# A change to a kernel

A Trainium2 kernel in raw Bass. Each change is traced through the code before it is run; then its result is given, and at the end why.

## The inputs

From the reference program:

~~~python
D_MODEL = 1024
BATCH = 1
SEQ = 512
DEPTH = 2
CHUNK = 64
N_META = 16
Q_BLOCK = 128
N_MIXERS = 3
NEG_INF = -1e30
REL_BUCKETS = 32
REL_MAX_DIST = 128
REL_HEADS = 16
D_FF = 2816
A_HEADS = 8
A_HD = 64
A_VD = 2 * A_HD
B_HEADS = 16
B_Q_RANK = 256
B_KV_RANK = 256
B_VD = 64
IDX_HEADS = 8
IDX_DIM = 64
TOPK_MAX = 256
C_Q_HEADS = 16
C_KV_HEADS = 2
C_GROUP = C_Q_HEADS // C_KV_HEADS
C_HD = 64
WINDOW = 128
WINDOW_CHUNKS = -(-WINDOW // CHUNK)
C_BEHIND = WINDOW_CHUNKS * CHUNK
DEPTH_2 = 1
HEAD_DIM = 64
ATTN_PATTERNS = ((128, 1), (512, 4), (2048, 16))
N_PATTERNS = 3
HEADS_PER_PATTERN = 4
N_ATTN_HEADS = N_PATTERNS * HEADS_PER_PATTERN
ATTN_WIDTH = N_ATTN_HEADS * HEAD_DIM
ATTN_OUT_WIDTH = HEADS_PER_PATTERN * HEAD_DIM
N_KEYS = ATTN_PATTERNS[0][0] // ATTN_PATTERNS[0][1] + 1
REL_MAX_DIST_2 = 2048
SSM_GROUP = 16
SSM_STATE = 64
SSM_WIDTH = 512
SSM_GROUPS = SSM_WIDTH // SSM_GROUP
DT_MIN = 1e-3
DT_MAX = 1e-1
MEM_LEN = 256
XATTN_HEADS = 4
XATTN_HEAD_DIM = 128
def setup_inputs(seed=0):
    out = dict(first_inputs(seed))
    for name, value in second_inputs(seed + 1).items():
        if name != "x":
            out[name + "_2"] = value
    return out
def setup_inputs(seed=0):
    import zlib
    import numpy as np
    out = dict(_drawn_inputs(seed))
    spreads = {}
    factors = {'a_lambda': 3.415,
     'b_q_norm': 8.0,
     'ffn1_norm_2': 8.0,
     'mix_norm_2': 8.0,
     'ssm_a_re_2': 64.0,
     'ssm_a_im_2': 35.472,
     'ssm_log_dt_2': 41.12,
     'ssm_b_re_2': 52.808,
     'ssm_b_im_2': 50.616,
     'ssm_c_re_2': 51.896,
     'ssm_c_im_2': 50.04,
     'mem_norm_2': 8.0,
     'ffn2_norm_2': 24.288,
     'final_norm_2': 7.944,
     'rel_table_2': 3.618}
    for name, (base, spread) in spreads.items():
        noise = np.random.default_rng([zlib.crc32(name.encode()), seed]).standard_normal(out[name].shape)
        drawn = base * np.exp(spread * noise) if base else spread * noise
        out[name] = __import__('jax').numpy.asarray(drawn.astype(out[name].dtype))
    for name, factor in factors.items():
        out[name] = (out[name] * factor).astype(out[name].dtype)
    return out
~~~

## The kernel

This version passes the check below. Parts that the changes do not touch are left out, as marked.

~~~python
import math
from contextlib import ExitStack
import numpy as np
import concourse.bass as bass
from concourse import mybir
F32 = mybir.dt.float32
F32R = mybir.dt.float32r
I32 = mybir.dt.int32
ALU = mybir.AluOpType
ACT = mybir.ActivationFunctionType
AX = mybir.AxisListType
P = 128
D = 1024
KC = D // P
META = 16
SEQ = 512
TOK = META + SEQ
# ... lines 18 to 21 left out
BUCKETS = 32
QT = SEQ // P
A_HEADS = 8
# ... lines 25 to 38 left out
BIAS_LEN = TOK + P - 1
D0, D1 = 2 * SEQ - 1, 2 * P - 1
DIL_LEN = D0 + 2 * D1
FFN_SEMS = (
    "w0 w1 f0 f1 f2 f3 f4 f5 rounded split x_hi x_lo squared sq_on summed rooted up_mm up_free up_gate "
    "up_silu up_prod g_hi g_lo dn_mm dn_h")
STAGE_SEMS = {
    "c_": (
        "loaded filled vec_mm vec_ev zeroed moved"),
    "fa_": FFN_SEMS,
    "a_": (
# ... lines 50 to 56 stand in the diff
    "bl_": (
        "there_g there_i there_cq there_kv there_q sq_a sq_d summed rooted normed idx_mm cq_mm kv_mm took "
        "gained kidx_sum q_sums kv_sum kidx_root q_mean q_root kv_root weighed kidx_on ckv_on qidx_mm"),
    "l_": (
        "q_mm q_ev squared added_sq ssq_mm i_mm relued i_added v_mm v_ev u_mean u_root scored logits expd "
# ... lines 62 to 64 left out
    "s_": (
        "c_in w0 w1 w2 w3 rounded split x_hi x_lo sq_a summed rooted normed chunk_mm u_ready b_wid c_wid b_turned "
        "c_turned b_taken c_taken shape tn0 tn1 rotated bu_mm scanned y_mm y_pre gated"),
    "d_": (
        "c_bd c_mem w0 w1 w2 w3 rounded split m_hi m_lo m_sq m_part m_mm m_root m_on proj_mm ev_a "
# ... lines 70 to 80 left out
def build(nc, x_t, meta_t, mem_t, bias_onehot, dil_onehot, rel_bias, dil_table, gains, wi, wo, w_out,
# ... lines 82 to 84 left out
    with top:
        def sb(ctx, name, shape, dt=F32):
            return ctx.enter_context(nc.sbuf_tensor(name, shape, dt))
# ... lines 88 to 96 left out
        def sems(ctx, tag):
            hold, got = armed.pop(tag)
            ctx.callback(hold.close)
            return got
# ... lines 101 to 104 left out
        acc = top.enter_context(nc.psum_tensor("acc", [P, 8, 512], F32))
        h = sb(top, "h", [P, KC, TOK])
        ident = sb(top, "ident", [P, P])
# ... lines 108 to 131 left out
        with ExitStack() as st:
# ... lines 133 to 138 left out
            loaded, filled, vec_mm, vec_ev, zeroed, moved = sems(st, "c_")
# ... lines 140 to 199 left out
        def ffn_stage(tag, at, n, parts, following, beside=(), ahead=None):
            pieces = split_tokens(n)
# ... lines 202 to 204 left out
            UP, DN = KC * 2 * P, HF * P
            LOADS, SLOT_LOADS = FC + 2 * KC, HF + KC
            FIRST = (4, 2)
            EXTRA = sum(FIRST) - 2
            last_part = len(parts) - 1
            with ExitStack() as st:
                xh = sb(st, tag + "xh", [P, KC, n], F32R)
                xl = sb(st, tag + "xl", [P, KC, n], F32R)
# ... lines 213 to 215 left out
                wh = sb(st, tag + "wh", [P, 2, UP], F32R)
                wl = sb(st, tag + "wl", [P, 2, UP], F32R)
# ... lines 218 to 242 left out
                with nc.Block() as block:
# ... lines 244 to 362 left out
                    def _(act):
# ... lines 364 to 379 left out
                        def root(p):
                            act.wait_ge(summed, 1 + p + 1)
                            act.activation(folded(rstd[:, :], n), acc[:, up_base(p, 1) + 2:up_base(p, 1) + 2 + np_, 0:wide],
                                           ACT.Sqrt, scale=1.0 / D, bias=eps_t[:, :]).then_inc(rooted, 1)
# ... lines 384 to 434 left out
                    def _(dve):
                        def split_weights(b, n_, done):
                            dve.wait_ge(rounded, done)
                            dve.tensor_tensor(wl[:, b, 0:n_], raw[:, b, 0:n_], wh[:, b, 0:n_].bitcast(F32),
                                              ALU.subtract).then_inc(split, 1)
# ... lines 440 to 494 left out
                        for p in range(len(parts)):
                            dve.wait_ge(rooted, 1 + p + 1)
# ... lines 497 to 533 left out
        BIAS0 = META + (QT - 1) * P
# ... lines 535 to 538 left out
        def diff_stage():
            REAL = range(1, QT + 1)
            HD3, CH = 3 * A_HEADS, KC * P
            NW = HD3 + KC
            RING = 4
            with ExitStack() as st:
                xh = sb(st, "a_xh", [P, KC, TOK], F32R)
                xl = sb(st, "a_xl", [P, KC, TOK], F32R)
                raw = sb(st, "a_raw", [P, RING, CH])
                wh = sb(st, "a_wh", [P, RING, CH], F32R)
                wl = sb(st, "a_wl", [P, RING, CH], F32R)
# ... lines 550 to 554 left out
                vm = sb(st, "a_vm", [META, A_HEADS, P])
# ... lines 556 to 561 left out
                qkm = sb(st, "a_qkm", [P, 2, A_HEADS, META])
                lgm = sb(st, "a_lgm", [META, 2, A_HEADS, META])
                pdm = sb(st, "a_pdm", [META, A_HEADS * META])
                mxm = sb(st, "a_mxm", [META, 2, A_HEADS])
                rm = sb(st, "a_rm", [META, 2, A_HEADS])
                ptmm = sb(st, "a_ptmm", [META, A_HEADS * META])
                om = sb(st, "a_om", [P, 2, A_HEADS * META])
# ... lines 569 to 574 left out
                lam_dot = sb(st, "a_lam_dot", [P, 2])
                lam_exp = sb(st, "a_lam_exp", [P, 2])
                nlam = sb(st, "a_nlam", [P, 1])
                g_qk = sb(st, "a_g_qk", [P, 2])
                g_sub = sb(st, "a_g_sub", [P, 1])
# ... lines 580 to 592 stand in the diff
                    return 4 * n + t
                def bias_at(t):
                    return BIAS0 - t * P + P - META
                with nc.Block() as block:
                    @block.sync
                    def _(sp):
                        def weights(c):
                            if c < HD3:
                                src = a_qkv[c // 3].rearrange("p (k s n) -> p k s n", k=KC, s=3)[:, :, c % 3, :]
                                to = raw[:, c % RING, :].rearrange("p (k n) -> p k n", k=KC)
                            else:
                                src, to = w_out[0, c - HD3], raw[:, c % RING, :]
# ... lines 605 to 612 left out
                        for c in range(RING, NW):
# ... lines 614 to 617 left out
                    def _(pool):
                        def split_weights(c):
                            pool.wait_ge(rounded, 1 + c + 1)
                            pool.tensor_tensor(wl[:, c % RING, :], raw[:, c % RING, :],
                                               wh[:, c % RING, :].bitcast(F32), ALU.subtract).then_inc(split, 1)
                        for c in range(2):
                            split_weights(c)
                        for k in range(1, KC, 2):
# ... lines 626 to 632 stand in the diff
                    def _(pe):
                        def product(c, b, to, first=False):
                            a, n = pieces[b]
                            for k in range(KC):
                                if first:
                                    pe.wait_ge((x_lo_d, x_lo_p)[k % 2], 1 + k // 2 + 1)
                                ks = slice(k * P, k * P + P)
                                for x, part in ((wh, xh), (wh, xl), (wl, xh)):
                                    last = pe.matmul(to, x[:, c % RING, ks], part[:, k, a:a + n],
                                                     start=k == 0 and x is wh and part is xh,
                                                     stop=k == KC - 1 and x is wl)
                            return last
                        def projected(n, s, halves=(0, 1)):
                            c = 3 * n + s
                            pe.wait_ge(split, 1 + c + 1)
                            for b in halves:
                                last = product(c, b, acc[:, b, 0:wide], first=c == 0 and b == 0)
                            if halves[-1] == 1:
                                last.then_inc(proj_mm, 1)
                        def sums(n):
                            pe.wait_ge(ev_q, 1 + 2 * n + 2)
                            if n >= 2:
                                pe.wait_ge(o_sq, 1 + n - 1)
                                pe.wait_ge(o_root, 1 + n - 1)
                            for s in range(2):
                                pe.matmul(acc[:, N_BANK + s, :], ones64[:, :], sq[:, s, META:], start=True, stop=True)
                            pe.matmul(acc[:, O_BANK, 256:256 + 2 * META], ones64[:, :], sq[:, :, 0:META],
                                      start=True, stop=True).then_inc(summed, 1)
                        def turn_values(n):
                            pe.wait_ge(ev_v, 1 + n + 1)
                            pe.transpose(acc[0:META, 1, 0:P], vt[:, 0:META], ident[:, :])
                            for j in range(QT):
                                last = pe.transpose(acc[:, 0, j * P:(j + 1) * P],
                                                    vt[:, META + j * P:META + (j + 1) * P], ident[:, :])
                            last.then_inc(v_turn, 1)
                        def scores(n, t):
# ... lines 669 to 671 left out
                            def one(m, to, at, first, end):
                                ms = slice(64 * m, 64 * m + 64)
# ... lines 674 to 681 left out
                        def turn(n, t):
                            s = t % 2
                            pe.wait_ge(weighed, 1 + step(n, t))
                            if n or t > 1:
                                pe.wait_ge(pt_there, 1 + step(n, t) - 1)
# ... lines 687 to 692 left out
                        def outputs(n):
                            pe.wait_ge(pt_there, 1 + step(n, QT))
                            pe.matmul(acc[:, O_BANK, :], vm[:, n, :], ptm[:, :], start=True, stop=False)
                            for j in range(QT):
                                last = pe.matmul(acc[:, O_BANK, j * P:], v[:, n % 2, j * P:(j + 1) * P],
                                                 pt[:, j, j * P:], start=False, stop=j == QT - 1)
                            last.then_inc(pv_mm, 1)
                        def out_sum(n):
                            pe.wait_ge(o_sq, 1 + n + 1)
                            pe.wait_ge(rooted, 1 + min(n + 2, A_HEADS))
                            pe.matmul(acc[:, N_BANK, :], ones[:, :], ow[:, 0, META:], start=True,
                                      stop=True).then_inc(o_sum, 1)
                        pe.wait_ge(sq_a, 2)
                        for b, (a, n) in enumerate(pieces):
                            last = pe.matmul(acc[:, 2 + b, 0:n], ones[:, :], sq[:, 0, a:a + n], start=False, stop=True)
                        last.then_inc(nsum, 1)
                        projected(0, 0)
                        pe.wait_ge(ev_q, 1 + 1)
                        projected(0, 1)
# ... lines 712 to 797 stand in the diff
                        def round_weights(c):
                            act.wait_ge(there[c % RING], 1 + 16 * (c // RING + 1))
                            act.activation(wh[:, c % RING, :], raw[:, c % RING, :], ACT.Copy).then_inc(rounded, 1)
                        def take_product(n, s):
                            c = 3 * n + s
                            act.wait_ge(proj_mm, 1 + c + 1)
                            src = acc[:, 0:2, 0:wide]
                            if s < 2:
                                if n:
                                    act.wait_ge(qk_on, 1 + n)
                                act.activation(folded(sq[:, s, :], TOK), src, ACT.Square)
                                act.activation(folded(qk[:, n % 2, s, :], TOK), src, ACT.Copy).then_inc(ev_q, 1)
# ... lines 810 to 813 left out
                        def root(n):
                            act.wait_ge(summed, 1 + n + 1)
                            act.activation(sq[:, :, META:], acc[:, N_BANK:N_BANK + 2, :], ACT.Sqrt, scale=1.0 / 64, bias=eps_t[:, :])
                            act.activation(sq[:, :, 0:META], acc[:, O_BANK, 256:256 + 2 * META].rearrange(
                                "p (s t) -> p s t", s=2), ACT.Sqrt, scale=1.0 / 64, bias=eps_t[:, :]).then_inc(rooted, 1)
                        def natural_values(n):
                            act.wait_ge(v_turn, 1 + n + 1)
                            act.activation(vm[:, n, :], acc[0:META, 1, 0:P], ACT.Copy)
                            act.activation(v[:, n % 2, :], acc[:, 0, :], ACT.Copy).then_inc(v_nat, 1)
                        def exps(n, t):
                            s, keys = t % 2, META + t * P
                            act.wait_ge(logits, 1 + step(n, t))
                            for m in range(2):
                                last = act.activation(lg[:, s, m, 0:keys], lg[:, s, m, 0:keys], ACT.Exp, scale=-1.0,
                                                      bias=nmx[:, s, m:m + 1], accum_out=den[:, s, m:m + 1])
                            last.then_inc(expd, 1)
                        def spread(n, t):
                            act.wait_ge(turned, 1 + step(n, t))
# ... lines 832 to 838 left out
                        def take_output(n):
                            act.wait_ge(pv_mm, 1 + n + 1)
                            if n:
                                act.wait_ge(o_on, 1 + n)
                            act.activation(ow[:, 0, META:], acc[:, O_BANK, :], ACT.Square)
                            act.activation(o[:, n, META:], acc[:, O_BANK, :], ACT.Copy).then_inc(o_sq, 1)
                        def out_root(n):
                            act.wait_ge(o_sum, 1 + n + 1)
                            act.activation(ow[:, 1, META:], acc[:, N_BANK, :], ACT.Sqrt, scale=1.0 / P,
                                           bias=eps_t[:, :]).then_inc(o_root, 1)
                        def round_output(k):
                            act.wait_ge(o_on, 1 + k + 1)
                            act.activation(xh[:, k, META:], o[:, k, META:], ACT.Copy).then_inc(oh, 1)
                        act.activation(sq[:, 0, :], h[:, KC - 1, :], ACT.Square).then_inc(sq_a, 1)
                        act.wait_ge(nsum, 2)
                        act.activation(folded(ow[:, 0, :], TOK), acc[:, 2:4, 0:wide], ACT.Sqrt,
                                       scale=1.0 / D, bias=eps_t[:, :]).then_inc(nroot, 1)
                        round_weights(0)
                        for k in range(KC):
# ... lines 858 to 860 left out
                            act.activation(xh[:, k, :], lg[:, 0, k % 2, :], ACT.Copy).then_inc(x_hi, 1)
                        for c in range(2, RING):
                            round_weights(c)
                        act.wait_ge(c_dot, 2)
                        act.activation(lam_exp[:, :], lam_dot[:, :], ACT.Exp).then_inc(c_exp, 1)
                        take_product(0, 0)
                        take_product(0, 1)
# ... lines 868 to 916 stand in the diff
                                round_weights(HD3 + c + RING)
                    @block.vector
                    def _(dve):
                        def logit(n, t):
# ... lines 921 to 923 left out
                            dve.wait_ge(scored, 1 + step(n, max(t, 2)))
                            for m in range(2):
                                dve.tensor_tensor_reduce(lg[:, s, m, lo:keys], acc[:, S_BANK + m, at0:at0 + keys - lo],
                                                         bias[:, m, n, y0 + lo:y0 + keys], -1.0, 3e38, ALU.add, ALU.min,
# ... lines 928 to 934 left out
                            if t == QT:
                                dve.drain()
                                dve.tensor_tensor(nmx[:, s, :], nmx[:, s, :], nm4[:, :], ALU.min).then_inc(logits, 1)
                            else:
                                dve.drain()
                                dve.sem_inc(logits, 1)
                        def weigh(n, t):
                            s, keys = t % 2, META + t * P
                            dve.wait_ge(expd, 1 + step(n, t))
# ... lines 944 to 946 left out
                            if step(n, t) > 2:
                                dve.wait_ge(turned, 1 + step(n, t) - 2)
# ... lines 949 to 953 left out
                        def norm_heads(n):
                            dve.wait_ge(rooted, 1 + n + 1)
# ... lines 956 to 961 left out
                            dve.tensor_copy(qkm[:, :, n, :], qk[:, n % 2, :, 0:META]).then_inc(qk_on, 1)
                        def norm_output(n):
                            dve.wait_ge(o_root, 1 + n + 1)
                            dve.reciprocal(ow[:, 1, META:], ow[:, 1, META:])
                            dve.drain()
                            dve.scalar_tensor_tensor(o[:, n, META:], o[:, n, META:], g_sub[:, :], ow[:, 1, META:],
                                                     ALU.mult, ALU.mult).then_inc(o_on, 1)
# ... lines 969 to 975 stand in the diff
                        for k in range(KC):
                            if k >= 2:
                                dve.wait_ge((x_lo_d, x_lo_p)[k % 2], 1 + (k - 2) // 2 + 1)
                            dve.scalar_tensor_tensor(lg[:, 0, k % 2, :], h[:, k, :], gain[:, 1, k:k + 1], ow[:, 0, :],
                                                     ALU.mult, ALU.mult).then_inc(normed, 1)
                            if k % 2 == 0:
                                dve.wait_ge(x_hi, 1 + k + 1)
                                dve.tensor_tensor(xl[:, k, :], lg[:, 0, 0, :], xh[:, k, :].bitcast(F32),
                                                  ALU.subtract).then_inc(x_lo_d, 1)
# ... lines 985 to 991 left out
                        dve.scalar_tensor_tensor(nlam[:, :], lam_exp[:, 1:2], -LAMBDA_INIT, lam_exp[:, 0:1],
                                                 ALU.add, ALU.subtract)
                        dve.wait_ge(c_bw, 17)
                        dve.memset(bw[0:CHUNK, :, TOK - CHUNK:TOK], MASKED)
                        dve.drain()
                        norm_heads(0)
# ... lines 998 to 1012 stand in the diff
                                dve.tensor_tensor(lgm[:, :, :, :], lgm[:, :, :, :], mxm[:, :, :].unsqueeze(3).to_broadcast(
                                    [META, 2, A_HEADS, META]), ALU.subtract).then_inc(m_logits, 1)
                            weigh(n, 1)
                            weigh(n, 2)
                            if not ahead:
                                dve.wait_ge(m_expd, 2)
                                dve.tensor_reduce(rm[:, :, :], lgm[:, :, :, :], AX.X, ALU.add)
# ... lines 1020 to 1024 left out
                                dve.tensor_tensor(lgm[:, :, :, :], lgm[:, :, :, :], rm[:, :, :].unsqueeze(3).to_broadcast(
                                    [META, 2, A_HEADS, META]), ALU.mult)
                                dve.drain()
                                dve.tensor_tensor(pdm[:, :], lgm[:, 0, :, :].rearrange("p h t -> p (h t)"),
                                                  lgm[:, 1, :, :].rearrange("p h t -> p (h t)"),
                                                  ALU.add).then_inc(m_weighed, 1)
                            logit(n, 3)
                            weigh(n, 3)
                            logit(n, 4)
# ... lines 1034 to 1052 stand in the diff
                                              folded(h[:, c, :], TOK), ALU.add).then_inc(added, 1)
        IDX_COLS = 4 * SEQ + TOK
        EARLY = IDX_COLS + 4 * TOK + 6 * SEQ + 2 * SEQ + 3 * 2 * RANK
        def early_parts(early):
            at, parts = 0, []
            for cols, shape, names in ((4 * SEQ, "p (c t) -> p c t", {"c": 4}), (TOK, None, {}),
# ... lines 1059 to 1062 left out
                part = early[:, at:at + cols]
                parts.append(part.rearrange(shape, **names) if shape else part)
                at += cols
            return parts
        def dsa_stage():
            with ExitStack() as st:
# ... lines 1069 to 1079 left out
                c_bw, uq0, uq1, uq2, uv_there = sems(st, "b_")
# ... lines 1081 to 1085 left out
        def latents(st, ckv, g_lat, widx, eps_q, uv, bw, c_bw, early, uq_there, uv_there):
# ... lines 1087 to 1099 left out
            (there_g, there_i, there_cq, there_kv, there_q, sq_a, sq_d, summed, rooted, normed, idx_mm, cq_mm,
             kv_mm, took, gained, kidx_sum, q_sums, kv_sum, kidx_root, q_mean, q_root, kv_root, weighed, kidx_on, ckv_on,
             qidx_mm) = sems(st, "bl_")
            pieces = split_tokens(TOK)
# ... lines 1104 to 1108 left out
            with nc.Block() as block:
# ... lines 1110 to 1121 left out
                def _(pe):
# ... lines 1123 to 1152 left out
                    pe.wait_ge(rooted, 2)
# ... lines 1154 to 1246 left out
        def latent_heads(st, ckv, vals, valm, g_lat, widx, eps_q, mb, mix, uv, bw, c_bw, early, uq_there, uv_there):
# ... lines 1248 to 1255 left out
            WIDTHS = [keys for _, _, keys, _ in REAL_TILES]
            LG_HEAD = sum(WIDTHS)
# ... lines 1258 to 1289 left out
            def lg_of(g):
                hd, t = STEPS_[g]
                at = LG_HEAD * (hd % 2) + sum(WIDTHS[:t])
                return early[:, at:at + WIDTHS[t]]
            with nc.Block() as block:
# ... lines 1295 to 1315 left out
                def _(pe):
# ... lines 1317 to 1326 left out
                    def sums(hd):
                        pe.wait_ge(added_sq, 1 + hd + 1)
                        for t in range(NT):
                            last = pe.matmul(acc[:, 7, B_HEADS * t + hd:B_HEADS * t + hd + 1], sq_sum[:, hd % 2, t * P:(t + 1) * P],
                                             ones[:, 0:1], start=True, stop=True)
                        last.then_inc(ssq_mm, 1)
                    def index_scores(n):
                        i, hd, a, b = jobs[n]
                        hs = slice(64 * (hd % 2), 64 * (hd % 2) + 64)
# ... lines 1336 to 1339 left out
                    def values(n):
                        j, half = v_jobs[n]
                        rows, at = (META, 0) if j < 0 else (P, META + j * P)
# ... lines 1343 to 1349 left out
                    def scores(g):
# ... lines 1351 to 1359 left out
                    def turn(g):
# ... lines 1361 to 1373 left out
                    def outputs(hd):
                        u = hd % 2
                        hs = slice(hd * 64, hd * 64 + 64)
                        pe.wait_ge(pt_ready, 1 + NT * (hd + 1))
                        pe.matmul(acc[0:64, O_BANK, :], valm[:, hs], ptm[0:META, u, :], start=True, stop=False)
                        for j in range(QT):
                            last = pe.matmul(acc[0:64, O_BANK, j * P:], vals[:, j, hs], pt[:, u, j, j * P:],
                                             start=False, stop=j == QT - 1)
                        last.then_inc(pv_mm, 1)
# ... lines 1383 to 1416 left out
                def _(act):
# ... lines 1418 to 1442 left out
                    def exps(g):
                        lg = lg_of(g)
                        act.wait_ge(logits, 1 + g + 1)
                        act.activation(lg, lg, ACT.Exp, scale=-1.0, bias=nmx[:, g % 8:g % 8 + 1],
                                       accum_out=den[:, g % 8:g % 8 + 1]).then_inc(expd, 1)
                    def spread(g):
# ... lines 1449 to 1542 left out
        MIX_RING, READY = 4, 3
        def mixer_stage(tables):
            with ExitStack() as st:
# ... lines 1546 to 1548 left out
                with ExitStack() as s1:
                    xn = sb(s1, "m_xn", [P, KC, SEQ])
                    xh = sb(s1, "m_xh", [P, KC, SEQ], F32R)
                    xl = sb(s1, "m_xl", [P, KC, SEQ], F32R)
# ... lines 1553 to 1707 left out
        def scan_stage(st, xn, xh, xl, ring, yg, tables):
            mag, sin_, cos_ = (tables.v[:, n, :] for n in (tables.MAG, tables.SIN, tables.COS))
            (NR, NI, DEN, C_RE, C_IM, T0, T1, T2, T3) = range(9)
            GATES = 3 * KC
            GATE_BANK = (6, 7)
            EARLY = 2
            U = 4
            NW, RING = U + GATES + READY, MIX_RING
            raw, wh, wl = ring
# ... lines 1717 to 1734 left out
            part = work[:, 0:4, :]
# ... lines 1736 to 1742 left out
            with nc.Block() as block:
# ... lines 1744 to 1796 left out
                def _(pe):
                    def product(j, to, first=False):
                        pe.wait_ge(split, 1 + j + 1)
                        for k in range(KC):
                            if first:
                                pe.wait_ge(x_lo, 1 + k + 1)
                            ks = slice(k * P, (k + 1) * P)
# ... lines 1804 to 2000 left out
        def heads_stage(st, xn, xh, xl, ring, yg, at_, xa):
            NEAR, CH, RING, PAIRS = SEQ + 3, KC * P, MIX_RING, SLOTS // 2
            raw, wh, wl = ring
# ... lines 2004 to 2029 left out
            def step(n, c):
                return SLOTS * n + c
# ... lines 2032 to 2068 left out
            with nc.Block() as block:
# ... lines 2070 to 2111 left out
                def _(pe):
                    def product(j, to, hi, lo):
                        for k in range(KC):
                            ks = slice(k * P, k * P + P)
# ... lines 2116 to 2136 left out
                    def turn_values(u):
# ... lines 2138 to 2150 left out
                    def scores(n, c):
# ... lines 2152 to 2162 left out
                    def turn(n, c):
                        s = c % 2
                        pe.wait_ge(weighed, 1 + step(n, c) + 1)
                        if n or c:
                            pe.wait_ge(pt_there, 1 + step(n, c))
                        for j in range(6):
                            last = pe.transpose(acc[:, T_BANK + j // 4, j % 4 * P:(j % 4 + 1) * P],
                                                lg[:, s, j * P:(j + 1) * P], ident[:, :])
                        last.then_inc(turned, 1)
                    def outputs(n, c):
# ... lines 2173 to 2309 left out
                    def exps(n, c):
                        s = c % 2
                        act.wait_ge(logits, 1 + step(n, c) + 1)
                        act.activation(lg[:, s, :], lg[:, s, :], ACT.Exp, scale=-1.0, bias=nmx[:, s:s + 1],
                                       accum_out=den[:, s:s + 1]).then_inc(expd, 1)
                    def spread(n, c):
                        act.wait_ge(turned, 1 + step(n, c) + 1)
                        if n or c:
                            act.wait_ge(pv_mm, 1 + step(n, c))
                        act.activation(pt[:, :, :].rearrange("p j q -> p (j q)"),
                                       acc[:, T_BANK:T_BANK + 2, :].rearrange("p b q -> p (b q)")[:, 0:WIDE],
                                       ACT.Copy).then_inc(pt_there, 1)
# ... lines 2322 to 2500 left out
        def out_stage(yg, at_, xa):
            GROUPS_ = [("yg", 4), ("yg", 4), ("at", 2), ("xa", 4)]
            NG, GLU = len(GROUPS_), 1
            W = sum(n for _, n in GROUPS_) * P
            RING, HELD = 3, 2
            PARTS = {"yg": (yg, 4, 0), "at": (at_, 2, 4), "xa": (xa, 4, 6)}
            with ExitStack() as st:
# ... lines 2508 to 2520 left out
                NW, EXTRA = 2 * KC, NG - 1
# ... lines 2522 to 2743 left out
    bias = one_hot(two_sided_bucket(rel), np.ones(BIAS_LEN, bool), BUCKETS)
# ... lines 2745 to 2796 left out
    st = lambda v: v.reshape(SC, P).T
# ... lines 2798 to 2804 left out
    for hd in range(SLOTS):
# ... lines 2806 to 2841 left out
~~~

## The check

Each version is built for the chip and then run in the instruction-level simulator with its race detector on. The run must end, and the outputs must be finite and agree with the reference within bounds. A version can fail by a data race, a semaphore race, a deadlock, NaN or inf, wrong values, a read of memory that it has not written, or a refusal by the build. The simulator fills memory that was never written with NaN and refuses most reads of bytes that still belong to an earlier tile.

## Change 1, to the kernel above

~~~diff
--- before.py
+++ after.py
@@ -50,7 +50,7 @@
         "c_in c_bw c_dot c_exp c_mask w0 w1 w2 w3 rounded split sq_a sq_d nsum nroot normed x_hi x_lo_d "
         "x_lo_p proj_mm ev_q ev_v summed rooted qk_on v_turn v_nat scored logits expd weighed turned pt_there "
         "pv_mm o_sq o_sum o_root o_on m_scored m_logits m_expd m_weighed m_turned m_pt m_pv m_sq m_sum m_root "
-        "m_on oh ol hm lm added"),
+        "m_on oh ol_p ol_d hm lm added"),
     "fb_": FFN_SEMS,
     "b_": (
         "c_bw uq0 uq1 uq2 uv_there"),
@@ -580,13 +580,16 @@
                 (c_in, c_bw, c_dot, c_exp, c_mask, w0, w1, w2, w3, rounded, split, sq_a, sq_d, nsum, nroot, normed, x_hi,
                  x_lo_d, x_lo_p, proj_mm, ev_q, ev_v, summed, rooted, qk_on, v_turn, v_nat, scored, logits, expd, weighed,
                  turned, pt_there, pv_mm, o_sq, o_sum, o_root, o_on, m_scored, m_logits, m_expd, m_weighed, m_turned,
-                 m_pt, m_pv, m_sq, m_sum, m_root, m_on, oh, ol, hm, lm, added) = sems(st, "a_")
+                 m_pt, m_pv, m_sq, m_sum, m_root, m_on, oh, ol_p, ol_d, hm, lm, added) = sems(st, "a_")
                 there = [w0, w1, w2, w3]
                 pieces = split_tokens(TOK)
                 wide = TOK // 2
                 bias = bw[:, :, :].rearrange("p (m h) c -> p m h c", m=2)
                 META_AT = 400
                 S_BANK, N_BANK, T_BANK, O_BANK = 2, 4, 6, 7
+                LAST_HEAD = A_HEADS - 1
+                BY_POOL = 6
+                M_BANK = (0, 5)
                 def score_at(t):
                     return META + P if t == 2 else 0
                 def step(n, t):
@@ -626,7 +629,13 @@
                             pool.wait_ge(x_hi, 1 + k + 1)
                             pool.tensor_tensor(xl[:, k, :], lg[:, 0, 1, :], xh[:, k, :].bitcast(F32),
                                                ALU.subtract).then_inc(x_lo_p, 1)
-                        for c in range(2, NW):
+                        for c in range(2, HD3 + RING):
+                            split_weights(c)
+                        for k in range(BY_POOL):
+                            pool.wait_ge(oh, 1 + k + 1)
+                            pool.tensor_tensor(xl[:, k, META:], o[:, k, META:], xh[:, k, META:].bitcast(F32),
+                                               ALU.subtract).then_inc(ol_p, 1)
+                        for c in range(HD3 + RING, NW):
                             split_weights(c)
                         arm(pool, "fb_")
                     @block.tensor
@@ -712,86 +721,118 @@
                         sums(0)
                         projected(0, 2)
                         turn_values(0)
-                        for n in range(A_HEADS):
-                            ahead = n + 1 < A_HEADS
-                            if ahead:
-                                pe.wait_ge(v_nat, 1 + n + 1)
-                                projected(n + 1, 0, (0,))
+                        for n in range(LAST_HEAD):
+                            pe.wait_ge(v_nat, 1 + n + 1)
+                            projected(n + 1, 0, (0,))
                             if n:
                                 out_sum(n - 1)
-                            if ahead:
-                                projected(n + 1, 0, (1,))
+                            projected(n + 1, 0, (1,))
                             pe.wait_ge(qk_on, 1 + n + 1)
                             if n:
                                 pe.wait_ge(logits, 1 + step(n - 1, QT))
                             for t in (1, 2):
                                 scores(n, t)
-                            if ahead:
-                                pe.wait_ge(ev_q, 1 + 2 * (n + 1) + 1)
-                                projected(n + 1, 1)
-                            else:
-                                pe.wait_ge(v_nat, 1 + n + 1)
-                                for hd in range(A_HEADS):
-                                    for m in range(2):
-                                        ms = slice(64 * m, 64 * m + 64)
-                                        last = pe.matmul(acc[0:META, m, hd * META:(hd + 1) * META], qkm[ms, 0, hd, :],
-                                                         qkm[ms, 1, hd, :], start=True, stop=True)
-                                last.then_inc(m_scored, 1)
+                            pe.wait_ge(ev_q, 1 + 2 * (n + 1) + 1)
+                            projected(n + 1, 1)
                             turn(n, 1)
                             pe.wait_ge(logits, 1 + step(n, 2))
                             scores(n, 3)
-                            if ahead:
-                                sums(n + 1)
+                            sums(n + 1)
                             turn(n, 2)
                             pe.wait_ge(logits, 1 + step(n, 3))
                             scores(n, 4)
-                            if ahead:
-                                pe.wait_ge(ev_q, 1 + 2 * (n + 1) + 2)
-                                projected(n + 1, 2, (0,))
-                            else:
-                                pe.wait_ge(m_weighed, 2)
-                                for hd in range(A_HEADS):
-                                    hs = slice(hd * META, (hd + 1) * META)
-                                    last = pe.transpose(acc[0:META, 0, hs], pdm[:, hs], ident[0:META, 0:META])
-                                last.then_inc(m_turned, 1)
+                            pe.wait_ge(ev_q, 1 + 2 * (n + 1) + 2)
+                            projected(n + 1, 2, (0,))
                             turn(n, 3)
-                            if ahead:
-                                projected(n + 1, 2, (1,))
-                            else:
-                                pe.wait_ge(m_pt, 2)
-                                for hd in range(A_HEADS):
-                                    hs = slice(hd * META, (hd + 1) * META)
-                                    last = pe.matmul(acc[:, 1, hs], vm[:, hd, :], ptmm[:, hs], start=True, stop=True)
-                                last.then_inc(m_pv, 1)
+                            projected(n + 1, 2, (1,))
                             if n:
                                 pe.wait_ge(o_sq, 1 + n)
-                            if ahead:
-                                pe.wait_ge(rooted, 1 + n + 2)
+                            pe.wait_ge(rooted, 1 + n + 2)
                             turn(n, 4)
-                            if ahead:
-                                turn_values(n + 1)
+                            turn_values(n + 1)
                             outputs(n)
+                        def out_part(c, b, heads):
+                            a, n = pieces[b]
+                            for k in heads:
+                                if k < BY_POOL:
+                                    pe.wait_ge(ol_p, 1 + k + 1)
+                                else:
+                                    pe.wait_ge(ol_d, 1 + k - BY_POOL + 1)
+                                ks = slice(k * P, k * P + P)
+                                for x, part in ((wh, xh), (wh, xl), (wl, xh)):
+                                    last = pe.matmul(acc[:, 2 * (c % 4) + b, 0:n], x[:, (HD3 + c) % RING, ks],
+                                                     part[:, k, a:a + n], start=k == 0 and x is wh and part is xh,
+                                                     stop=k == KC - 1 and x is wl)
+                            return last
+                        n = LAST_HEAD
+                        pe.wait_ge(v_nat, 1 + n + 1)
+                        out_sum(n - 1)
+                        pe.wait_ge(split, 1 + HD3 + 1)
+                        out_part(0, 1, range(0, 2))
+                        pe.wait_ge(qk_on, 1 + n + 1)
+                        pe.wait_ge(logits, 1 + step(n - 1, QT))
+                        for t in (1, 2):
+                            scores(n, t)
+                        for m in range(2):
+                            for hd in range(A_HEADS):
+                                ms = slice(64 * m, 64 * m + 64)
+                                last = pe.matmul(acc[0:META, M_BANK[m], hd * META:(hd + 1) * META], qkm[ms, 0, hd, :],
+                                                 qkm[ms, 1, hd, :], start=True, stop=True)
+                        last.then_inc(m_scored, 1)
+                        out_part(0, 1, range(2, 4))
+                        turn(n, 1)
+                        pe.wait_ge(logits, 1 + step(n, 2))
+                        scores(n, 3)
+                        out_part(0, 1, range(4, BY_POOL))
+                        turn(n, 2)
+                        pe.wait_ge(logits, 1 + step(n, 3))
+                        scores(n, 4)
+                        pe.wait_ge(split, 1 + HD3 + 2 + 1)
+                        pe.wait_ge(m_logits, 2)
+                        out_part(2, 1, range(0, 2))
+                        pe.wait_ge(m_weighed, 2)
+                        for hd in range(A_HEADS):
+                            hs = slice(hd * META, (hd + 1) * META)
+                            last = pe.transpose(acc[0:META, 0, 2 * P + hd * META:2 * P + (hd + 1) * META], pdm[:, hs],
+                                                ident[0:META, 0:META])
+                        last.then_inc(m_turned, 1)
+                        turn(n, 3)
+                        out_part(2, 1, range(2, 4))
+                        pe.wait_ge(m_pt, 2)
+                        for hd in range(A_HEADS):
+                            hs = slice(hd * META, (hd + 1) * META)
+                            last = pe.matmul(acc[:, 0, 3 * P + hd * META:3 * P + (hd + 1) * META], vm[:, hd, :],
+                                             ptmm[:, hs], start=True, stop=True)
+                        last.then_inc(m_pv, 1)
+                        out_part(2, 1, range(4, BY_POOL))
+                        pe.wait_ge(o_sq, 1 + n)
+                        turn(n, 4)
                         pe.wait_ge(m_sq, 2)
                         pe.matmul(acc[:, 0, 0:P], ones[:, :], om[:, 0, :], start=True, stop=True).then_inc(m_sum, 1)
-                        out_sum(A_HEADS - 1)
+                        outputs(n)
+                        pe.wait_ge(logits, 1 + step(n, QT))
+                        out_part(1, 1, range(0, BY_POOL))
+                        out_sum(n)
+                        for c in (0, 2, 1):
+                            out_part(c, 1, (BY_POOL,))
                         pe.wait_ge(hm, 2)
                         pe.wait_ge(lm, 2)
                         pe.wait_ge(m_root, 2)
+                        for c in range(2):
+                            out_part(c, 0, range(0, LAST_HEAD))
+                        for c in range(2):
+                            for b in range(2):
+                                last = out_part(c, b, (LAST_HEAD,))
+                            last.then_inc(proj_mm, 1)
                         pe.wait_ge(o_root, 1 + A_HEADS)
-                        for c in range(KC):
+                        out_part(2, 1, (LAST_HEAD,))
+                        out_part(2, 0, range(KC)).then_inc(proj_mm, 1)
+                        for c in range(3, KC):
                             pe.wait_ge(split, 1 + HD3 + c + 1)
                             if c >= 4:
                                 pe.wait_ge(added, 1 + c - 3)
                             for b in range(2):
-                                a, n = pieces[b]
-                                for k in range(KC):
-                                    if c == 0 and b == 0:
-                                        pe.wait_ge(ol, 1 + k + 1)
-                                    ks = slice(k * P, k * P + P)
-                                    for x, part in ((wh, xh), (wh, xl), (wl, xh)):
-                                        last = pe.matmul(acc[:, 2 * (c % 4) + b, 0:n], x[:, (HD3 + c) % RING, ks],
-                                                         part[:, k, a:a + n], start=k == 0 and x is wh and part is xh,
-                                                         stop=k == KC - 1 and x is wl)
+                                last = out_part(c, b, range(KC))
                             last.then_inc(proj_mm, 1)
                     @block.scalar
                     def _(act):
@@ -868,49 +909,53 @@
                         root(0)
                         take_product(0, 2)
                         natural_values(0)
-                        for n in range(A_HEADS):
-                            ahead = n + 1 < A_HEADS
+                        for n in range(LAST_HEAD):
                             if n:
                                 out_root(n - 1)
-                            if ahead:
-                                take_product(n + 1, 0)
+                            take_product(n + 1, 0)
                             exps(n, 1)
                             exps(n, 2)
-                            if ahead:
-                                take_product(n + 1, 1)
-                            else:
-                                act.wait_ge(m_logits, 2)
-                                act.activation(lgm[:, :, :, :], lgm[:, :, :, :], ACT.Exp).then_inc(m_expd, 1)
+                            take_product(n + 1, 1)
                             spread(n, 1)
                             exps(n, 3)
-                            if ahead:
-                                root(n + 1)
+                            root(n + 1)
                             spread(n, 2)
                             exps(n, 4)
-                            if not ahead:
-                                act.wait_ge(m_turned, 2)
-                                act.activation(ptmm[:, :], acc[0:META, 0, 0:P], ACT.Copy).then_inc(m_pt, 1)
                             spread(n, 3)
-                            if ahead:
-                                take_product(n + 1, 2)
-                            else:
-                                for k in range(A_HEADS - 1):
+                            take_product(n + 1, 2)
+                            spread(n, 4)
+                            natural_values(n + 1)
+                            if n + 1 == LAST_HEAD:
+                                for k in range(BY_POOL):
                                     round_output(k)
-                                act.wait_ge(m_pv, 2)
-                                act.activation(om[:, 0, :], acc[:, 1, 0:P], ACT.Square)
-                                act.activation(o[:, :, 0:META], acc[:, 1, 0:P].rearrange("p (h t) -> p h t", h=A_HEADS),
-                                               ACT.Copy).then_inc(m_sq, 1)
-                            spread(n, 4)
-                            if ahead:
-                                natural_values(n + 1)
                             take_output(n)
+                        n = LAST_HEAD
+                        out_root(n - 1)
+                        exps(n, 1)
+                        exps(n, 2)
+                        act.wait_ge(m_logits, 2)
+                        act.activation(lgm[:, :, :, :], lgm[:, :, :, :], ACT.Exp).then_inc(m_expd, 1)
+                        spread(n, 1)
+                        exps(n, 3)
+                        spread(n, 2)
+                        exps(n, 4)
+                        act.wait_ge(m_turned, 2)
+                        act.activation(ptmm[:, :], acc[0:META, 0, 2 * P:3 * P], ACT.Copy).then_inc(m_pt, 1)
+                        spread(n, 3)
+                        act.wait_ge(m_pv, 2)
+                        act.activation(om[:, 0, :], acc[:, 0, 3 * P:4 * P], ACT.Square)
+                        act.activation(o[:, :, 0:META], acc[:, 0, 3 * P:4 * P].rearrange("p (h t) -> p h t", h=A_HEADS),
+                                       ACT.Copy).then_inc(m_sq, 1)
+                        spread(n, 4)
                         act.wait_ge(m_sum, 2)
                         act.activation(om[:, 1, :], acc[:, 0, 0:P], ACT.Sqrt, scale=1.0 / P,
                                        bias=eps_t[:, :]).then_inc(m_root, 1)
-                        out_root(A_HEADS - 1)
+                        round_output(n - 1)
                         act.wait_ge(m_on, 2)
                         act.activation(xh[:, :, 0:META], o[:, :, 0:META], ACT.Copy).then_inc(hm, 1)
-                        round_output(A_HEADS - 1)
+                        take_output(n)
+                        out_root(n)
+                        round_output(n)
                         for c in range(KC):
                             act.wait_ge(proj_mm, 1 + HD3 + c + 1)
                             if HD3 + c + RING < NW:
@@ -969,7 +1014,7 @@
                         def rest_of_output(k):
                             dve.wait_ge(oh, 1 + k + 1)
                             dve.tensor_tensor(xl[:, k, META:], o[:, k, META:], xh[:, k, META:].bitcast(F32),
-                                              ALU.subtract).then_inc(ol, 1)
+                                              ALU.subtract).then_inc(ol_d, 1)
                         dve.wait_ge(nroot, 2)
                         dve.reciprocal(ow[:, 0, :], ow[:, 0, :])
                         dve.drain()
@@ -998,15 +1043,16 @@
                         dve.wait_ge(x_lo_p, 1 + KC // 2)
                         for n in range(A_HEADS):
                             ahead = n + 1 < A_HEADS
-                            if n:
+                            if n and ahead:
                                 norm_output(n - 1)
                             logit(n, 1)
                             logit(n, 2)
                             if not ahead:
                                 dve.wait_ge(m_scored, 2)
-                                dve.tensor_tensor(lgm[:, :, :, :],
-                                                  acc[0:META, 0:2, 0:P].rearrange("p m (h t) -> p m h t", h=A_HEADS),
-                                                  bias[0:META, :, :, BIAS0:BIAS0 + META], ALU.add)
+                                for m in range(2):
+                                    dve.tensor_tensor(lgm[:, m, :, :],
+                                                      acc[0:META, M_BANK[m], 0:P].rearrange("p (h t) -> p h t", h=A_HEADS),
+                                                      bias[0:META, m, :, BIAS0:BIAS0 + META], ALU.add)
                                 dve.drain()
                                 dve.tensor_reduce(mxm[:, :, :], lgm[:, :, :, :], AX.X, ALU.max)
                                 dve.drain()
@@ -1034,19 +1080,19 @@
                             weigh(n, 4)
                             if ahead:
                                 norm_heads(n + 1)
-                        for k in range(A_HEADS - 1):
-                            rest_of_output(k)
+                        norm_output(LAST_HEAD - 1)
                         dve.wait_ge(m_root, 2)
                         dve.reciprocal(om[:, 1, :], om[:, 1, :])
                         dve.drain()
                         dve.scalar_tensor_tensor(o[:, :, 0:META], o[:, :, 0:META], g_sub[:, :],
                                                  om[:, 1, :].rearrange("p (h t) -> p h t", h=A_HEADS),
                                                  ALU.mult, ALU.mult).then_inc(m_on, 1)
-                        norm_output(A_HEADS - 1)
+                        rest_of_output(LAST_HEAD - 1)
                         dve.wait_ge(hm, 2)
                         dve.tensor_tensor(xl[:, :, 0:META], o[:, :, 0:META], xh[:, :, 0:META].bitcast(F32),
                                           ALU.subtract).then_inc(lm, 1)
-                        rest_of_output(A_HEADS - 1)
+                        norm_output(LAST_HEAD)
+                        rest_of_output(LAST_HEAD)
                         for c in range(KC):
                             dve.wait_ge(proj_mm, 1 + HD3 + c + 1)
                             dve.tensor_tensor(folded(h[:, c, :], TOK), acc[:, 2 * (c % 4):2 * (c % 4) + 2, 0:wide],
~~~

### Trace

1. Hunks, in order.
- Semaphores: `ol` becomes `ol_p ol_d`; adds `LAST_HEAD`=7, `BY_POOL`=6, `M_BANK`=(0,5).
- Pool: `split_weights` for c=2..27, then six `xl[:, k, META:]` writes (`oh`, `ol_p`), then c=28..31.
- PE: the loop covers heads 0..6. Head 7 is unrolled with `out_part` into bank `2*(c%4)+b`. Meta scores go to banks 0 and 5, meta transposes to bank 0 columns 256..383, meta products to bank 0 columns 384..511.
- ACT: `round_output(0..5)` moves into trip n=6; `take_output(7)` moves after `hm`.
- DVE: `norm_output(6)` moves after the loop; `lgm` is added per m; `rest_of_output` runs for k=6,7 only.

2. Are `oh`, `ol_p` and the early `xh`/`xl` writes sound? Semaphores start at 1.
- ACT trip n=6 runs `round_output(k)`, k=0..5, each waiting `o_on >= k+2`, so 7 at k=5.
- DVE issues `norm_output(5)` at the top of n=6. It needs `o_root >= 7`, from `out_root(5)` at the top of ACT's n=6. No cycle forms.
- `xh[:, k, META:]` is overwritten after `natural_values(7)`, which waits on `v_turn` 9, a PE increment placed after `projected(7, 2, (1,))`. The Trainium skill, PSUM — Partial Sum Buffer, states that matmuls complete in program order, so PE's reads of `xh` and `xl` are over.
- Pool operands are all SBUF. `ol_p` reaches 7 and `out_part` waits `k+2`, at most 7. `ol_d` waits are 2 for k=6 and 3 for k=7, which matches two `rest_of_output` calls. This closes.

3. Can Pool block before its `xl` loop? It needs `rounded` up to chunk 27. After the change ACT rounds `HD3 + c + RING` = 28..31 in the final loop. The rounding of chunks 4..27 is not in the diff; it would sit in lines 810 to 813, which are left out. Chunk 27 uses slot 3 after chunk 23, the values product of head 7, which `take_product(7, 2)` consumes before `round_output(0)`. Nothing printed makes a cycle.

4. Weight waits of `out_part`. Chunk 24 is behind `split >= 26`. Chunk 26 is behind `1 + HD3 + 2 + 1` = 28, and Pool is the only incrementer, in the order 25, 26, so that wait covers `out_part(1, ...)` as well. Chunks 27..31 keep their own waits.

5. Bank 1, `out_part(0, 1, ...)`. It opens at k=0 with start, after `pe.wait_ge(v_nat, 9)`. `natural_values(7)` read `acc[0:META, 1, 0:P]` just before the instruction that increments `v_nat`. The meta scores and products have left bank 1, so no other start lands there until k=7. The group is intact.

6. Bank 0. Meta scores for m=0 in columns 0..127 are read by DVE before `m_logits`.
- The transposes wait on `m_weighed`, which comes later on DVE.
- ACT reads columns 256..383 and raises `m_pt`; the products wait for it.
- ACT reads columns 384..511 and raises `m_sq`; the `m_sum` matmul waits for it.
- `out_part(0, 0, ...)` follows `pe.wait_ge(m_root, 2)`. Each PE write is fenced from the engine read before it.

7. Bank 5. It is `N_BANK + 1`, last read by `root(7)`. PE waited on `rooted >= 9` in trip n=6. `out_part(2, 1, range(0, 2))` starts after `pe.wait_ge(m_logits, 2)`, which closes the DVE read of `M_BANK[1]`. `out_sum(7)` writes only bank 4, so the group opened in bank 5 survives.

8. Bank 3, `out_part(1, 1, range(0, 6))`. It is `S_BANK + 1`, and the write waits on `logits >= 1 + step(7, 4)` = 33, the last logit. `out_part(1, 0, ...)` into bank 2 comes later still.

9. Bank 4. `out_sum(6)` waits on `o_sq` 8 and `rooted` 9. `out_sum(7)` overwrites bank 4 and waits on `o_sq >= 9`, raised by `take_output(7)`, which ACT issues after `out_root(6)`. `out_part(2, 0, range(8))` follows `o_root >= 9`.

10. `ow[:, 1]`, the moved `norm_output(6)`. It reads `ow[:, 1, META:]`, and `out_root(7)` overwrites it. `take_output(7)` waits on `o_on >= 8`, which is `norm_output(6)`, and `round_output(6)` waits on the same value. Ordered. `out_root(6)` overwrites after `norm_output(5)`, which `take_output(6)` waited for with `o_on >= 7`.

11. `ow[:, 0]` in `take_output(7)`: is the Square ordered after PE's read in `out_sum(6)`? It waits on `pv_mm` 9, a later PE increment. Closed.

12. Deadlock in the tail, run by hand.
- PE before `outputs(7)` needs `m_sq`; ACT raises it after `spread(7, 3)` and `m_pv`, both issued earlier on PE.
- ACT then runs `spread(7, 4)`, which needs `turn(7, 4)`. It then waits on `m_sum` and raises `m_root`.
- `round_output(6)` needs `norm_output(6)`, which DVE reaches after `weigh(7, 4)`; it raises `oh` to 8.
- DVE raises `m_on` after `m_root`, then `rest_of_output(6)` (`oh >= 8`), then waits on `hm`, which ACT raises after `m_on`.
- PE: `outputs(7)` needs `pt_there` 33 from `spread(7, 4)`. `out_sum(7)` needs `take_output(7)`, which needs only `pv_mm`, `m_on` and `o_on`.
- `ol_d` 2, `hm`, `lm` then arrive. `ol_d` 3 needs `out_root(7)`, `norm_output(7)` and `round_output(7)`, none of which waits on later PE work. The chain ends.

13. Token ranges. Piece b=1 should be columns 264..527, from `wide` = 264; `split_tokens` is left out. The early b=1 parts then read no meta columns, and every b=0 part comes after `hm` and `lm`. Writes of `xh[:, :, 0:META]` do not overlap the b=1 reads.

14. Groups and `proj_mm`.
- (0,1): k 0-1, 2-3, 4-5, 6, 7. (1,1): 0-5, 6, 7. (2,1): 0-1, 2-3, 4-5, 6, 7. (0,0) and (1,0): 0-6, 7. (2,0): 0-7. Each has one start and one stop.
- Increments come in the order c=0, 1, 2, then 3..7, each on the last matmul of its chunk, for eight in total. DVE's reads of banks 0-1 and ACT's re-rounding of slot 0 wait on `proj_mm` 26.
- While DVE reads banks 0-1, PE writes at most banks 2-7, so the banks are distinct.

15. Banks 6 and 7 at c=3. The last ACT read of bank 7 is `take_output(7)` and of bank 6 is `spread(7, 4)`. Both come before `out_root(7)`, which PE waits on with `o_root >= 9`. Whether `turn(7, 4)` spills into bank 7 is in left-out lines; the kept `pe.wait_ge(o_sq, 8)` precedes it, and `outputs(7)` waits on `pt_there` 33.

16. Reordered meta scores. With m outermost, the rows 0-63 tile writes bank 0 and the rows 64-127 tile writes bank 5, so the two row tiles write different banks. The Trainium skill, PSUM — Partial Sum Buffer, warns that two row tiles writing one bank collide. The neighbours are `scores(7, 2)` in banks 2-3 and `out_part` in bank 1, so none shares a bank. The first full-row write to bank 5 waits on `m_logits`.

17. DVE `lgm[:, m]` adds have one PSUM input, shapes [16, 8, 16], and the same drain follows them. Both halves are written before the reduce.

18. Weighing. No printed line yields a race, a cycle or a broken group. The riskiest new accesses are the long-open groups in banks 1, 3 and 5, closed by `pe.wait_ge(v_nat, 1 + n + 1)`, `pe.wait_ge(logits, 1 + step(n, QT))` and `pe.wait_ge(m_logits, 2)`. The remaining doubt lies in left-out lines and in the count of semaphores, which grows by one. The version should pass.

Verdict before the run: it passes the check (chance of passing: 80 in 100).

### Result

The version passed the check. It also gave the right result on a Trainium2 chip.

## Why change 1 passed

A near version failed with a data race:

~~~text
PsumBankConflict: PSUM bank conflict (core 0): PE WRITE(acc) and the earlier PE WRITE(acc) both use PSUM bank 0, partitions 0-31, and nothing orders them: the earlier instruction is PE instruction #4623 and engine PE is only synchronized with PE instructions through #4604. PSUM collision: two Tensor Engine matmuls from different row tiles (stationary operands at SBUF partitions 0 and 64, tiling mode 64x32) write the same PSUM bank quadrant (partitions 0-15 and 0-15) without ordering. The PE array runs different row tiles of one tiling mode concurrently; on trn2 this is NRT error 1004 (PSUM_COLLISION) at 4 or more fp32 columns per matmul and silently wrong sums at 1-2 columns.
[cut]
~~~

From that version to this one:

~~~diff
--- before.py
+++ after.py
@@ -590,4 +590,5 @@
                 LAST_HEAD = A_HEADS - 1
                 BY_POOL = 6
+                M_BANK = (0, 5)
                 def score_at(t):
                     return META + P if t == 2 else 0
@@ -776,6 +777,5 @@
                             for hd in range(A_HEADS):
                                 ms = slice(64 * m, 64 * m + 64)
-                                at = m * P + hd * META
-                                last = pe.matmul(acc[0:META, 0, at:at + META], qkm[ms, 0, hd, :],
+                                last = pe.matmul(acc[0:META, M_BANK[m], hd * META:(hd + 1) * META], qkm[ms, 0, hd, :],
                                                  qkm[ms, 1, hd, :], start=True, stop=True)
                         last.then_inc(m_scored, 1)
@@ -789,4 +789,5 @@
                         scores(n, 4)
                         pe.wait_ge(split, 1 + HD3 + 2 + 1)
+                        pe.wait_ge(m_logits, 2)
                         out_part(2, 1, range(0, 2))
                         pe.wait_ge(m_weighed, 2)
@@ -1049,7 +1050,8 @@
                             if not ahead:
                                 dve.wait_ge(m_scored, 2)
-                                dve.tensor_tensor(lgm[:, :, :, :],
-                                                  acc[0:META, 0, 0:2 * P].rearrange("p (m h t) -> p m h t", m=2, h=A_HEADS),
-                                                  bias[0:META, :, :, BIAS0:BIAS0 + META], ALU.add)
+                                for m in range(2):
+                                    dve.tensor_tensor(lgm[:, m, :, :],
+                                                      acc[0:META, M_BANK[m], 0:P].rearrange("p (h t) -> p h t", h=A_HEADS),
+                                                      bias[0:META, m, :, BIAS0:BIAS0 + META], ALU.add)
                                 dve.drain()
                                 dve.tensor_reduce(mxm[:, :, :], lgm[:, :, :, :], AX.X, ALU.max)
~~~

The most fragile place is the meta scores. `ms = slice(64 * m, 64 * m + 64)` puts the stationary operand `qkm[ms, 0, hd, :]` at partition 0 for m=0 and at partition 64 for m=1, so the two sets run in different row tiles. The Trainium skill, PSUM — Partial Sum Buffer, states that different row tiles may not use one bank at once and that software must order them.

The kernel before the change wrote `acc[0:META, m, ...]`, banks 0 and 1. Bank 1 now holds the open group of `out_part(0, 1, ...)`, so m=1 had to move. The near version wrote both halves to `acc[0:META, 0, at:at + META]`. Its message matches this: bank 0, output partitions 0-15, operands at partitions 0 and 64, no ordering. The pair is likely the last m=0 matmuls against the first m=1 matmul. Disjoint columns do not help, and message and page agree.

This version writes `acc[0:META, M_BANK[m], ...]` with `M_BANK = (0, 5)`. Bank 5 is free after `root(7)`, since PE waited `rooted >= 9` in trip n=6. It is reused by `out_part(2, 1, range(0, 2))` only after `pe.wait_ge(m_logits, 2)`, which follows DVE's read. The near version lacks that wait too, but it keeps both halves in bank 0; no version with bank 5 and without the wait is shown.

The trace in hindsight. The forecast was right. Step 16 decided it: the two row tiles write banks 0 and 5. Step 7 closed the reuse of bank 5 with `pe.wait_ge(m_logits, 2)`. No conclusion of a step is found false, but step 12 words one point wrongly: `spread(7, 3)` is issued on ACT, and what PE issued earlier is the `turn(7, 3)` that it waits for. Step 18 ranked the open groups as riskiest and left out the row-tile choice that broke the near version. Steps 3, 13 and 15 rested on left-out lines, as did step 16's banks for `scores(7, 2)` and step 8's reading of `logit`. The result settles these doubts: the extra semaphore builds, the rounding of chunks 4..27 forms no cycle, and the early b=1 parts gave right values.

To carry over. When matmuls of one tiling mode whose stationary operands start at different partitions (here 0 and 64) are moved to new PSUM places, check that each row tile keeps a bank quadrant of its own or is ordered by a wait or an explicit drain, since disjoint columns of one bank quadrant still collide. Then check that the newly borrowed bank's last reader is waited for before the next group opens there.
